# A change to a kernel

A Trainium2 kernel in raw Bass. Each change is traced through the code before it is run; then its result is given, and at the end why.

## The inputs

From the reference program:

~~~python
D_MODEL = 2048
BATCH = 1
SEQ = 256
DEPTH = 1
N_MIXERS = 2
EPS = 1e-6
ML_HEADS = 8
ML_DQK = 128
ML_DV = 256
ML_CHUNK = 64
GATE_CAP = 15.0
SW_HEADS = 32
SW_KV_HEADS = 4
SW_HEAD_DIM = 64
SW_WINDOW = 128
SW_BLOCK = 128
D_FF = 5632
CONV_WIDTH = 3
kernel_name = "hybrid_mlstm_swa_convffn_adaln"
_drawn_inputs = setup_inputs
def setup_inputs(seed: int = 0) -> dict:
    key = jax.random.key(seed)
    ks = jax.random.split(key, 24)
    D, F = D_MODEL, D_FF
    H = ML_HEADS
    ml_in = 2 * H * ML_DQK + 2 * H * ML_DV + 2 * H
    sw_in = (SW_HEADS + 2 * SW_KV_HEADS) * SW_HEAD_DIM
    def nrm(k, shape, scale):
        return jax.random.normal(k, shape, jnp.float32) * scale
    f_bias = jnp.linspace(3.0, 6.0, H, dtype=jnp.float32)
    gate_bias = jnp.concatenate([nrm(ks[4], (H,), 0.1), f_bias + nrm(ks[5], (H,), 0.1)])
    return {
        "x": nrm(ks[0], (BATCH, SEQ, D), 1.0),
        "c": nrm(ks[1], (BATCH, D), 1.0),
        "l0_w_mod": nrm(ks[2], (D, 6 * D), 0.5 * D ** -0.5),
        "l0_b_mod": nrm(ks[3], (6 * D,), 0.01),
        "l0_w_in": nrm(ks[6], (D, ml_in), D ** -0.5),
        "l0_gate_bias": gate_bias,
        "l0_h_norm": 1.0 + nrm(ks[7], (H * ML_DV,), 0.02),
        "l0_w_out": nrm(ks[8], (H * ML_DV, D), (H * ML_DV) ** -0.5),
        "l0_w_up": nrm(ks[9], (D, 2 * F), D ** -0.5),
        "l0_conv_w": nrm(ks[10], (CONV_WIDTH, 2 * F), CONV_WIDTH ** -0.5),
        "l0_conv_b": nrm(ks[11], (2 * F,), 0.01),
        "l0_w_down": nrm(ks[12], (F, D), F ** -0.5),
        "l1_w_mod": nrm(ks[13], (D, 6 * D), 0.5 * D ** -0.5),
        "l1_b_mod": nrm(ks[14], (6 * D,), 0.01),
        "l1_w_qkv": nrm(ks[15], (D, sw_in), D ** -0.5),
        "l1_q_norm": 1.0 + nrm(ks[16], (SW_HEAD_DIM,), 0.02),
        "l1_k_norm": 1.0 + nrm(ks[17], (SW_HEAD_DIM,), 0.02),
        "l1_sinks": nrm(ks[18], (SW_HEADS,), 1.0),
        "l1_w_out": nrm(ks[19], (SW_HEADS * SW_HEAD_DIM, D), (SW_HEADS * SW_HEAD_DIM) ** -0.5),
        "l1_w_up": nrm(ks[20], (D, 2 * F), D ** -0.5),
        "l1_conv_w": nrm(ks[21], (CONV_WIDTH, 2 * F), CONV_WIDTH ** -0.5),
        "l1_conv_b": nrm(ks[22], (2 * F,), 0.01),
        "l1_w_down": nrm(ks[23], (F, D), F ** -0.5),
    }
def setup_inputs(seed=0):
    import zlib
    import numpy as np
    out = dict(_drawn_inputs(seed))
    spreads = {}
    factors = {'l0_b_mod': 4.938, 'l0_h_norm': 78.974, 'l0_conv_b': 87.613}
    for name, (base, spread) in spreads.items():
        noise = np.random.default_rng([zlib.crc32(name.encode()), seed]).standard_normal(out[name].shape)
        drawn = base * np.exp(spread * noise) if base else spread * noise
        out[name] = __import__('jax').numpy.asarray(drawn.astype(out[name].dtype))
    for name, factor in factors.items():
        out[name] = (out[name] * factor).astype(out[name].dtype)
    return out
~~~

## The kernel

This version passes the check below. Parts that the changes do not touch are left out, as marked.

~~~python
import concourse.bass as bass
from concourse import mybir
from contextlib import ExitStack
def hybrid_mlstm_convffn_adaln_kernel(nc, x_d, c_d, w_mod, b_mod, w_in, gate_bias, h_norm, w_out,
                                      w_up, conv_w, conv_b, w_down, out_d):
    f32 = mybir.dt.float32
    f32r = mybir.dt.float32r
    ALU = mybir.AluOpType
    ACT = mybir.ActivationFunctionType
    ds = bass.ds
    P = 128
    SEQ, D = x_d.shape[1], x_d.shape[2]
    TB = SEQ // P
    KT = D // P
    H = gate_bias.shape[0] // 2
    DV = h_norm.shape[0] // H
    DK = (w_in.shape[1] - 2 * H * DV - 2 * H) // (2 * H)
    F = w_down.shape[0]
    FT = F // P
    COL_K, COL_V, COL_O, COL_G = H * DK, 2 * H * DK, 2 * H * DK + H * DV, 2 * H * DK + 2 * H * DV
    EPS, GATE_CAP = 1e-6, 15.0
    QUARTER = 512
    UNIT = D
    HALF = UNIT // 2
    assert (TB, KT, DK, DV, H) == (2, 16, 128, 256, 8) and FT == 44
    K_FIRST = 6
    PAIRS = (K_FIRST // 2, (KT - K_FIRST) // 2)
# ... lines 28 to 31 left out
    STRIPS = len(PASS[0])
    V_PASS1 = STRIPS * PAIRS[0]
    V_VO = V_PASS1 + 4 * PAIRS[1]
    V_OUT = V_PASS1 + STRIPS * PAIRS[1]
    STRIP_COL = {"K": COL_K, "Q": 0, "V": COL_V, "O": COL_O}
# ... lines 37 to 44 left out
    F_TILE = [0, 16, 32]
    OUT_ORDER = [(0, 0), (0, 1), (0, 2), (1, 0), (1, 1), (1, 2), (0, 3), (1, 3)] \
        + [(q, g) for q in (2, 3) for g in range(4)]
# ... lines 48 to 55 stand in the diff
    WIDE = (85, 128)
    MODS_ALONE = 2 * KT
    MOD_SLOT = [V_PASS1 + p for p in (5, 7, 8, 10, 12, 13, 15, 17, 18)] \
        + [V_VO + e for e in (0, 1, 3, 4, 6, 8, 9, 11, 13, 14, 16, 18, 19, 21, 23, 24, 26, 28, 29, 31, 33, 34,
                              36, 38)] \
        + [V_OUT + f for f in (2, 4, 5, 7, 9, 10, 12, 13, 15, 17, 19, 21, 23, 26, 28)]
# ... lines 62 to 72 left out
    GROUP = 3 * P
# ... lines 74 to 77 left out
    with ExitStack() as ctx:
        def sem(name):
            return ctx.enter_context(nc.semaphore(name))
        KB = 1024
        BASE = (nc.sbuf_base + 63) // 64 * 64
        def place(name, shape, offset, dt=f32):
            return nc.alloc_sbuf_tensor_at(name, shape, dt, offset=BASE + offset)
# ... lines 85 to 90 left out
        w_hi = place("w_hi", [P, 4, HALF], 48 * KB, f32r)
        w_lo = place("w_lo", [P, 4, HALF], 64 * KB, f32r)
        acc = place("acc", [P, 2, D], 80 * KB)
        g_bc = place("g_bc", [P, D], 96 * KB)
# ... lines 95 to 100 left out
        mod_wide = place("mod_wide", [P, 2, D], 136 * KB)
# ... lines 102 to 104 left out
        xn0 = place("xn0", [P, TB, D], 152 * KB)
        v = place("v", [P, H, TB, DV + 1], 168 * KB)
        o_lo = place("o_lo", [P, KT * SEQ], 168 * KB, f32r)
        act_lo = place("act_lo", [P, 16 * SEQ], 168 * KB, f32r)
        V_END = 168 * KB + 4 * H * TB * (DV + 1)
# ... lines 110 to 116 stand in the diff
        hn_rows = place("hn_rows", [KT, P], 96 * KB + 512)
        cv_rows = place("cv_rows", [2 * FT, 4, P], 194 * KB)
        weights = place("weights", [P, 384], 104 * KB)
# ... lines 120 to 133 left out
        y_acc = place("y_acc", [P, TB, D], 184 * KB)
        conv_gate = place("conv_gate", [P, 2, SEQ], 80 * KB)
        conv_val = place("conv_val", [P, 2, SEQ], 82 * KB)
        act_full = place("act_full", [P, 2, SEQ], 84 * KB)
        up_sum = place("up_sum", [P, 2, SEQ], 86 * KB)
# ... lines 139 to 145 stand in the diff
        c_wide = place("c_wide", [P, KT // 4 + 1, P], V_END)
        wg_raw = place("wg_raw", [P, KT, 2 * H], tail + 5 * KB)
        m_row = place("m_row", [H, SEQ], tail + 5 * KB)
        ones_row = place("ones_row", [H, SEQ], tail + 4 * KB)
        y_tmp = place("y_tmp", [P, TB, QUARTER], tail + 2 * KB)
        cT = place("cT", [P, KT], tail + 6144)
        hnT = place("hnT", [P, KT], tail + 6208)
        cvT = place("cvT", [P, 4 * 2 * FT], tail + 6272)
        scale_p = place("scale_p", [P, KT], tail + 7680)
        shift_p = place("shift_p", [P, KT], tail + 7744)
        small = place("small", [P, 14, TB], tail + 7808)
        (ss, ms, rstd, den_sq, h_ss, h_ms, minus_half) = (small[:, n, :] for n in range(7))
        gate_b, gate_b15 = small[0:G_ROWS, 11, 0:1], small[0:G_ROWS, 12, 0:1]
        h_scale = small[:, 13, :]
        ps = ctx.enter_context(nc.psum_tensor("ps", [P, 8, 512], f32))
# ... lines 161 to 178 left out
        half_done = sem("half_done")
# ... lines 180 to 186 left out
        colsum_done = sem("colsum_done")
# ... lines 188 to 191 left out
        sc_made = sem("sc_made")
        sq_made = sem("sq_made")
        ms_made = sem("ms_made")
        rstd_made = sem("rstd_made")
        xn_made = sem("xn_made")
        xT_ready = sem("xT_ready")
        xT_copied = sem("xT_copied")
        ss_summed, eps_set = sem("ss_summed"), sem("eps_set")
        raw_gated, y_gated = sem("raw_gated"), sem("y_gated")
        y_last, z_made, diag_made, rstd_row, t_made = (sem("y_last"), sem("z_made"), sem("diag_made"),
                                                       sem("rstd_row"), sem("t_made"))
# ... lines 203 to 214 left out
        rows_summed, rows_copied = sem("rows_summed"), sem("rows_copied")
# ... lines 216 to 221 left out
        exp_made, probs_made, pv_done = sem("exp_made"), sem("probs_made"), sem("pv_done")
        den_sq_made, h_ss_made, h_ms_made = sem("den_sq_made"), sem("h_ss_made"), sem("h_ms_made")
        h_scale_made = sem("h_scale_made")
# ... lines 225 to 231 stand in the diff
        out_stored = sem("out_stored")
        RAW0 = 8
# ... lines 234 to 257 left out
        def last_parts(q, t):
            return [(0, SEQ), (SEQ, QUARTER)] if (q, t) == (3, 1) else [(0, QUARTER)]
# ... lines 260 to 267 left out
        def first_sum(n, k):
            behind = n == 1 and k >= 2
            c0 = (k - 2 if behind else k) * WIDE[n]
# ... lines 271 to 444 left out
        def _(pool):
# ... lines 446 to 459 left out
            def clear_acc(n):
                nc.gpsimd.memset(acc[:, n % 2, :], 0.0).then_inc(acc_cleared, 1)
                pool.wait_ge(acc_cleared, n + 1)
                col = MOD_ORDER[n]
# ... lines 464 to 476 left out
            for n in range(4):
                for j in range(2):
                    src = wg_raw[:, 4 * n:4 * n + 4, j * H:(j + 1) * H]
                    hi = wg[:, n, j, :].rearrange("p (k h) -> p k h", h=H)
                    lo = wg[:, n, 2 + j, :].rearrange("p (k h) -> p k h", h=H)
# ... lines 482 to 490 left out
            def head(h):
                pool.wait_ge(h_ms_made, 2 * h + 2)
                wait_from_1(pool, gated_made, 2 * h)
                nc.gpsimd.tensor_tensor(h_scale, h_ms, minus_half, ALU.pow).then_inc(h_scale_made, 1)
# ... lines 495 to 522 left out
            def add_y(i):
                for t in range(TB):
                    pool.wait_ge(y_scaled, 4 + 2 * i + t + 1)
                    part = x[:, t, ds(i * QUARTER, QUARTER)]
                    nc.gpsimd.tensor_tensor(part, part, y_tmp[:, t, :], ALU.add).then_inc(x_added, 1)
# ... lines 528 to 539 stand in the diff
                        pair = F_TILE[n] + k
                        part = ds((2 * i + k) * SEQ, SEQ)
                        pool.wait_ge(silu_made, 2 * i + pair + 1)
                        pool.wait_ge(conv_done, 4 * i + 2 * pair + 2)
                        nc.gpsimd.tensor_tensor(act_full[:, k, :], conv_gate[:, k, :],
                                                conv_val[:, k, :], ALU.mult).then_inc(prod_made, 1)
                        pool.wait_ge(prod_made, 2 * i + pair + 1)
                        pool.wait_ge(act_hi_made, 2 * i + pair + 1)
                        nc.gpsimd.tensor_tensor(act_lo[:, part], act_full[:, k, :],
                                                act_hi[:, part].bitcast(f32), ALU.subtract)\
                                 .then_inc(pair_done, 1)
                if n == 1:
                    store_gate(1)
                    pool.wait_ge(y_scaled, 4 + 8)
                    spread_gate(1)
        @block.scalar
        def _(act):
            def split_hi(v, plus=0):
# ... lines 558 to 561 left out
                elif v % 2 == 0:
                    act.wait_ge(raw_in[v // 2 % 4], 16 * ((v - V_OUT) // 8 + 1) + 2 * plus)
                if v >= 2 * U_LAST:
                    act.wait_ge(raw_gated, 2 * (v - 2 * U_LAST) + 2)
                nc.scalar.activation(w_hi[:, v % 4, :], raw_half(v), ACT.Copy).then_inc(w_hi_made, 1)
            def first_hi(c):
                act.wait_ge(half_done, V_UP + c - 3)
                if c < 4:
                    act.wait_ge(raw_in[c], 16 * ((V_UP - V_OUT) // 8 + 1))
                nc.scalar.activation(w_hi[:, c % 4, :], raw_half(V_UP + FIRST_HALVES[c]), ACT.Copy)\
                         .then_inc(w_hi_made, 1)
# ... lines 573 to 580 left out
            def sums_of_squares():
                for t in range(TB):
                    nc.scalar.activation(xn0[:, t, :], x[:, t, :], ACT.Square,
                                         accum_out=ss[:, t:t + 1]).then_inc(sq_made, 1)
            def normalise(n):
                act.wait_ge(rstd_made, n + 1)
                for t in range(TB):
                    nc.scalar.activation(xn0[:, t, :], x[:, t, :], ACT.Copy,
                                         scale=rstd[:, t:t + 1]).then_inc(xn_made, 1)
            def copy_xT0():
                for g in range(KT // 2):
                    act.wait_ge(xT_ready, g + 1)
                    nc.scalar.activation(xnT[:, 2 * g:2 * g + 2, :],
                                         ps[:, 4 + g % 4, :].rearrange("p (k t) -> p k t", k=2),
                                         ACT.Copy).then_inc(xT_copied, 1)
# ... lines 596 to 609 left out
            nc.scalar.activation(cT[:], ps[:, 0, 0:KT], ACT.Copy).then_inc(params_made, 1)
            for n in range(2):
                col = MOD_ORDER[n]
# ... lines 613 to 620 left out
            nc.scalar.activation(hnT[:], ps[:, 1, 0:KT], ACT.Copy).then_inc(params_made, 1)
            copy_xT0()
            def scale_shift(n, count, src, out, plus_one):
                act.wait_ge(colsum_done, count)
                if plus_one:
                    nc.scalar.activation(out, src, ACT.Copy, bias=1.0).then_inc(sc_made, 1)
                else:
# ... lines 628 to 634 stand in the diff
            def store_strip(m):
                for b in range(2):
                    nc.scalar.activation(strip_sums(0, m)[b], bank_heads(0, m, b), ACT.Copy)\
                             .then_inc(evac0, 1)
            def seed_strip(m):
                if m == STRIPS:
                    act.wait_ge(evac0, 2 * (STRIPS - 1))
                elif m == STRIPS + 1:
# ... lines 643 to 654 left out
            def gates(e):
# ... lines 656 to 659 left out
                if e == -3:
                    act.wait_ge(g_added, 2)
                    act.wait_ge(gb_scaled, 3)
                    nc.scalar.activation(th[:], g_sum[:], ACT.Tanh, bias=gate_b15,
                                         scale=1.0 / GATE_CAP).then_inc(th_made, 1)
# ... lines 665 to 742 left out
            def attend(e):
# ... lines 744 to 751 left out
                if h is not None:
# ... lines 753 to 756 left out
                    nc.scalar.activation(weights[:, 0:SEQ], m_bc[h][:], ACT.Exp,
                                         bias=a_em[:, 0, h:h + 1], scale=-1.0).then_inc(exp_made, 1)
                    nc.scalar.activation(weights[:, SEQ:SEQ + P], m_bc[h][:, P:SEQ], ACT.Exp,
                                         bias=a_em[:, 1, h:h + 1], scale=-1.0).then_inc(exp_made, 1)
                h = head_at(e, E_PV + 1)
                if h is not None:
# ... lines 763 to 766 left out
                    for t in range(TB):
                        nc.scalar.activation(h_junk[:, t, :], ps[:, 2 + t, 0:DV], ACT.Square,
                                             scale=float(DV) ** -0.5, accum_out=h_ss[:, t:t + 1])\
                                 .then_inc(h_ss_made, 1)
                h = head_at(e, E_HT + 1)
                if h is not None:
                    act.wait_ge(hT_ready, h + 1)
                    for j in range(2):
                        nc.scalar.activation(o_hi[:, (2 * h + j) * SEQ:(2 * h + j + 1) * SEQ],
                                             ps[:, 0, j * SEQ:(j + 1) * SEQ], ACT.Copy,
                                             scale=hnT[:, 2 * h + j:2 * h + j + 1])\
# ... lines 778 to 780 left out
            for p in range(V_VO, V_OUT):
                slot_hi(p)
                if (p - V_VO) % PAIRS[1] == 0:
                    take_strip(STRIPS + 4 + (p - V_VO) // PAIRS[1] - 1)
# ... lines 785 to 790 stand in the diff
                    act.wait_ge(sq_made, TB + 2 * (q - 1) + t + 1)
                nc.scalar.activation(sq_junk[:, t * QUARTER:(t + 1) * QUARTER],
                                     x[:, t, q * QUARTER:(q + 1) * QUARTER], ACT.Square,
                                     scale=float(D) ** -0.5, accum_out=ss_quarter[:, t, q:q + 1])\
                         .then_inc(sq_made, 1)
            def take_z(q):
                act.wait_ge(xT_ready, KT // 2 + q + 1)
                if q == 2:
                    act.wait_ge(mod_done, 2 + 3 * KT)
                for j in range(4):
                    k = 4 * q + j
                    nc.scalar.activation(xnT[:, k, :],
                                         ps[:, 2 + j // 2, (j % 2) * SEQ:(j % 2 + 1) * SEQ],
# ... lines 804 to 818 stand in the diff
                attend(V_OUT + f - V_VO)
                if f == 13:
                    scale_shift(3, 6, turned(1, QUARTER, 4), scale_p[:].rearrange("p (j b) -> p j b", j=4), True)
                    act.wait_ge(sc_made, 6)
                if f == 9:
                    act.wait_ge(scores_made, H)
                    copy_rows(1, 1)
# ... lines 826 to 836 left out
                       .then_inc(cv_in, 16)
            for k in range(KT):
# ... lines 839 to 851 stand in the diff
            def take_y(n, q):
                if n:
                    act.wait_ge(y_seeded, 2 * (4 * (n - 1) + q) + 2)
                for t in range(TB):
                    nc.scalar.activation(y_acc[:, t, q * QUARTER:(q + 1) * QUARTER],
                                         ps[:, 2 * (q % 2) + t, :], ACT.Copy).then_inc(y_taken, 1)
            def seed_y(n, q):
# ... lines 859 to 861 left out
                if n == 2 and q >= 2:
                    act.wait_ge(y_scaled, 4 + 8 + 2 * (q - 2) + 2)
# ... lines 864 to 869 left out
            def take_low(r):
                act.wait_ge(half_done, V_UP + 5 + r)
# ... lines 872 to 875 left out
            def first_tap(r):
                act.wait_ge(up_made, r + 1)
                col = (FT if r % 2 else 0) + r // 2
                nc.scalar.activation((conv_val if r % 2 else conv_gate)[:, r // 2, :], up_sum[:, r % 2, :],
                                     ACT.Identity, bias=cvT[:, ds(col + 3 * 2 * FT, 1)],
                                     scale=cvT[:, ds(col + 2 * 2 * FT, 1)]).then_inc(conv_base, 1)
# ... lines 882 to 898 left out
            for n, tiles in enumerate(CHUNKS):
                with act.Fori(int(n == 0), tiles // 2) as i:
                    for r in range(4):
# ... lines 902 to 904 left out
                        col = 2 * i + (FT if r % 2 else 0) + pair
# ... lines 906 to 918 left out
                        nc.scalar.activation(dst, up_sum[:, r % 2, :], ACT.Identity,
                                             bias=cvT[:, ds(col + 3 * 2 * FT, 1)],
                                             scale=cvT[:, ds(col + 2 * 2 * FT, 1)])\
# ... lines 922 to 943 left out
        def _(dve):
# ... lines 945 to 1118 left out
            def scale_y(yq, unit_end):
                bank = 4 + 2 * (yq % 2)
                dve.wait_ge(half_done, 2 * unit_end + 2)
                dve.wait_ge(g_bc_in, 16)
                for t in range(TB):
                    dve.wait_ge(x_added, 2 * yq + t + 1)
                    nc.vector.tensor_tensor(y_tmp[:, t, :], ps[:, bank + t, :],
                                            g_bc[:, yq * QUARTER:(yq + 1) * QUARTER], ALU.mult)\
                             .then_inc(y_scaled, 1)
            last_cols = slice(3 * QUARTER, 4 * QUARTER)
            def gate_raw(v):
                if v % 2 == 0:
                    dve.wait_ge(raw_in[v // 2 % 4], 16 * ((v - V_OUT) // 8 + 1))
                half = raw_half(v)
                for j in range(2):
                    part = half[:, j * QUARTER:(j + 1) * QUARTER]
                    nc.vector.tensor_tensor(part, part, g_bc[:, last_cols], ALU.mult).then_inc(raw_gated, 1)
            def gate_y():
                dve.wait_ge(g_bc_in, 32)
                dve.wait_ge(y_taken, 2 * 8)
                for t in range(TB):
                    nc.vector.tensor_tensor(y_acc[:, t, last_cols], y_acc[:, t, last_cols],
                                            g_bc[:, last_cols], ALU.mult).then_inc(y_gated, 1)
            def finish_last():
                for t in range(TB):
                    if t == 0:
                        dve.wait_ge(y_last, 2)
                    else:
                        dve.wait_ge(half_done, 2 * N_UNITS)
                    dve.wait_ge(x_added, 2 * 7 + t + 1)
                    for c0, c1 in last_parts(3, t):
                        part = x[:, t, 3 * QUARTER + c0:3 * QUARTER + c1]
                        nc.vector.tensor_tensor(part, part, ps[:, 2 + t, c0:c1], ALU.add).then_inc(x_added, 1)
            def finish(q):
                part = slice(q * QUARTER, (q + 1) * QUARTER)
                dve.wait_ge(g_bc_in, 32)
                for t in range(TB):
                    if t == 0:
                        dve.wait_ge(half_done, 2 * (U_DOWN[2] + 3 * q + 3))
                    dve.wait_ge(x_added, 2 * (4 + q) + t + 1)
                    nc.vector.tensor_tensor(y_tmp[:, t, :], ps[:, 2 * (q % 2) + t, :], g_bc[:, part],
                                            ALU.mult).then_inc(y_scaled, 1)
                    dve.wait_ge(y_scaled, 4 + 2 * (4 + q) + t + 1)
                    nc.vector.tensor_tensor(x[:, t, part], x[:, t, part], y_tmp[:, t, :], ALU.add)\
                             .then_inc(x_added, 1)
            for f in range(31):
                if f < 29:
                    split_lo(V_OUT + f + 3)
                else:
                    first_lo(f - 29)
                attend(V_OUT + f - V_VO)
                if f in (14, 16, 24):
                    q = (14, 16, 24).index(f)
# ... lines 1172 to 1207 stand in the diff
                    normalise(k)
                if k >= 2:
                    shift_lo(k - 2)
# ... lines 1211 to 1215 left out
            def add_g2(tile, plus):
# ... lines 1217 to 1219 left out
                nc.vector.scalar_tensor_tensor(out=acc[:, 1, :], in0=mod_raw[:, 0, :],
                                               scalar=cT[:, ds(tile + plus, 1)], in1=acc[:, 1, :],
                                               op0=ALU.mult, op1=ALU.add).then_inc(mod_done, 1)
            def take_up(n, r, i):
                w, total = 2 * F_TILE[n] + r, up_sum[:, r % 2, :]
                dve.wait_ge(low_taken, 4 * i + w + 1)
                nc.vector.tensor_tensor(total, ps[:, 4 + r, 0:SEQ], total, ALU.add).then_inc(up_made, 1)
            def convolve(n, r, i):
# ... lines 1228 to 1230 left out
                col = 2 * i + (FT if r % 2 else 0) + pair
# ... lines 1232 to 1279 left out
        def _(pe):
            mm = nc.tensor.matmul
# ... lines 1282 to 1290 left out
            def up_unit(u, w, plus=0):
# ... lines 1292 to 1299 left out
                last.then_inc(half_done, 1)
# ... lines 1301 to 1305 left out
                last.then_inc(half_done, 1)
            def b_half(u, half, banks, group, groups, act_hi3, act_lo3, clear=True):
                v = 2 * u + half
                pe.wait_ge(raw_done, RAW0 + v + 1)
                for j in range(2):
                    k = 4 * group + 2 * half + j
                    first, final = k == 0 and clear, k == 4 * groups - 1
                    hi = w_hi[:, v % 4, j * QUARTER:(j + 1) * QUARTER]
                    lo = w_lo[:, v % 4, j * QUARTER:(j + 1) * QUARTER]
                    for t in range(TB):
                        out = ps[:, banks + t, :]
                        s_hi = act_hi3[:, k, t * P:(t + 1) * P]
                        s_lo = act_lo3[:, k, t * P:(t + 1) * P]
                        mm(out, s_hi, hi, start=first, stop=False, skip_group_check=True)
                        mm(out, s_hi, lo, start=False, stop=False, skip_group_check=True)
                        last = mm(out, s_lo, hi, start=False, stop=final, skip_group_check=True)
                last.then_inc(half_done, 1)
            def last_unit(u, banks, k0, act_hi3, act_lo3):
                pe.wait_ge(raw_done, RAW0 + 2 * u + 2)
                for t in range(TB):
                    out = ps[:, banks + t, :]
                    for j in range(4):
                        v, c0 = 2 * u + j // 2, (j % 2) * QUARTER
                        hi, lo = w_hi[:, v % 4, c0:c0 + QUARTER], w_lo[:, v % 4, c0:c0 + QUARTER]
                        s_hi = act_hi3[:, k0 + j, t * P:(t + 1) * P]
                        s_lo = act_lo3[:, k0 + j, t * P:(t + 1) * P]
                        mm(out, s_hi, hi, start=False, stop=False, skip_group_check=True)
                        mm(out, s_hi, lo, start=False, stop=False, skip_group_check=True)
                        last = mm(out, s_lo, hi, start=False, stop=(j == 3), skip_group_check=True)
                        if t and j % 2:
                            last.then_inc(half_done, 1)
                    if t == 0:
                        last.then_inc(y_last, 1)
            def first_in_half():
                bank = strip_banks(0)
                for part in range(3):
                    if part == 0:
                        pe.wait_ge(w_hi_made, 1)
                    if part == 1:
                        pe.wait_ge(raw_done, RAW0 + 1)
                    for k in range(2):
                        if part == 0:
                            pe.wait_ge(hm_hi_made, k + 1)
                        if part == 2:
# ... lines 1350 to 1355 left out
                last.then_inc(half_done, 1)
            def in_half(vh):
                n, m, kp = strip_of(vh)
                bank = strip_banks(m)
                first, final = (0, 2 * PAIRS[0] - 1) if n == 0 else (2 * PAIRS[0], KT - 1)
# ... lines 1361 to 1366 left out
                for i in range(2):
# ... lines 1368 to 1372 left out
                    hi = w_hi[:, vh % 4, i * QUARTER:(i + 1) * QUARTER]
                    lo = w_lo[:, vh % 4, i * QUARTER:(i + 1) * QUARTER]
# ... lines 1375 to 1388 left out
                last.then_inc(half_done, 1)
            def transpose_kq(s):
# ... lines 1391 to 1393 left out
                for i in range(4):
                    f = (H if kind == "Q" else 0) + 4 * j + i
                    for t in range(TB):
                        c0 = (i % 2) * SEQ + t * P
                        last = nc.tensor.transpose(ps[:, i // 2, c0:c0 + P], kq_rows[:, f, t, :],
                                                   ident[:])
                last.then_inc(kqT_ready, 1)
            def column_sums(n, bank, first, last_k, start=True):
                for k in range(first, last_k):
# ... lines 1403 to 1413 stand in the diff
                              acc[:, n % 2, c0:c0 + width], start=True, stop=True)
                return last
            def turn_rows(s, bank, width):
                pe.wait_ge(rows_copied, s + 1)
                for b in range(width // P):
                    last = nc.tensor.transpose(ps[:, bank, b * P:(b + 1) * P],
                                               sum_rows[s][:, b * P:(b + 1) * P], ident[:])
                last.then_inc(colsum_done, 1)
# ... lines 1422 to 1428 left out
            def transpose_x0():
                pe.wait_ge(xn_made, TB)
                pe.wait_ge(params_made, 2)
                for g in range(KT // 2):
# ... lines 1433 to 1439 left out
                    last.then_inc(xT_ready, 1)
            pe.wait_ge(consts_made, 4)
            pe.wait_ge(silu_c, 1)
            nc.tensor.transpose(ps[:, 0, 0:KT], c_rows[:], ident[0:KT, 0:KT]).then_inc(params_T, 1)
            pe.wait_ge(still_made, 1)
            pe.wait_ge(hn_in, 16)
            nc.tensor.transpose(ps[:, 1, 0:KT], hn_rows[:], ident[0:KT, 0:KT]).then_inc(params_T, 1)
# ... lines 1447 to 1478 left out
            def gate_sums(k0):
# ... lines 1480 to 1483 left out
                for k in range(k0, k0 + 2):
                    c0 = k // 4 * 4 * F_ROW0 + k % 4 * H
# ... lines 1486 to 1565 left out
            def transpose_quarter(q):
                pe.wait_ge(x_added, 2 + 2 * q + 2)
                if q:
                    pe.wait_ge(z_made, 4 * q)
                else:
                    pe.wait_ge(gated_made, 2 * H)
                for j in range(4):
                    k = 4 * q + j
                    for t in range(TB):
                        c0 = (j % 2) * SEQ + t * P
                        last = nc.tensor.transpose(ps[:, 2 + j // 2, c0:c0 + P],
                                                   x[:, t, k * P:(k + 1) * P], ident[:])
                last.then_inc(xT_ready, 1)
            for r in range(16):
                q, g = OUT_ORDER[r]
                if g == 0:
                    if q < 2:
                        pe.wait_ge(evac1, 2 * (STRIPS - 1 + q))
                    else:
                        pe.wait_ge(y_scaled, 4 + 2 * (q - 1))
# ... lines 1586 to 1589 left out
                for half in range(2):
                    b_half(U_OUT + r, half, 4 + 2 * (q % 2), g, 4, o_hi3, o_lo3)
                    attend(V_OUT + 2 * r + half - V_VO)
                    if 2 * r + half in (18, 21, 27):
                        transpose_quarter((18, 21, 27).index(2 * r + half))
                    if r == 4 and half == 0:
                        pe.wait_ge(mod_done, 2 + 2 * KT)
                        pe.wait_ge(probs_made, H)
                        tiled_sums(3, 1, [j * QUARTER for j in range(4)], QUARTER).then_inc(rows_summed, 1)
                    elif r == 5 and half == 0:
# ... lines 1600 to 1620 stand in the diff
                    if k == 0:
                        pe.wait_ge(hm_hi_made, KT + 1)
                        for part in range(2):
                            if part == 1:
                                pe.wait_ge(hm_made, KT + 1)
                            for r in range(2):
                                mm(ps[:, 4 + r, part * SEQ:(part + 1) * SEQ], w_hi[:, r, 0:P],
                                   hm[:, 0, part, :], start=(part == 0), stop=False,
# ... lines 1629 to 1635 left out
                    for r in range(2):
                        last = up_lo(r, c + r, k, stop=(k == KT - 1))
                        if k == k0 + KT // 2 - 1:
                            last.then_inc(half_done, 1)
            def unit_half(c, r, k0):
# ... lines 1641 to 1646 left out
                last.then_inc(half_done, 1)
            act_hi3 = act_hi[:].rearrange("p (k t) -> p k t", k=16)
            act_lo3 = act_lo[:].rearrange("p (k t) -> p k t", k=16)
# ... lines 1650 to 1656 stand in the diff
            unit_half(7, 3, KT // 2)
            pe.wait_ge(up_made, 1)
            for n, tiles in enumerate(CHUNKS):
# ... lines 1660 to 1663 left out
                for r in range(tiles):
# ... lines 1665 to 1677 left out
                    if n == 1 and r == 6:
                        pe.wait_ge(mod_done, 2 + 4 * KT)
                        pe.wait_ge(up_made, 2 * F_TILE[2])
                        tiled_sums(5, 4, [j * QUARTER for j in range(4)], QUARTER).then_inc(g_summed, 1)
# ... lines 1682 to 1700 left out
~~~

## The check

Each version is built for the chip and then run in the instruction-level simulator with its race detector on. The run must end, and the outputs must be finite and agree with the reference within bounds. A version can fail by a data race, a semaphore race, a deadlock, NaN or inf, wrong values, a read of memory that it has not written, or a refusal by the build. The simulator fills memory that was never written with NaN and refuses most reads of bytes that still belong to an earlier tile. The race detector takes semaphore waits and drains, with what follows from them, as order. Queue order serves between TensorE's matmuls and transposes, except in the row-tile case below; on another engine it does not order a compute instruction's write after an earlier compute instruction's read, whatever the distance. It also counts as data races, when nothing orders them, two engines on one PSUM bank and 32-partition quadrant, reads included; two matmuls from different row tiles of one tiling mode into one bank and quadrant; and two Pool instructions in which different Q7 cores both read or both write the same 16 partitions, the cores being counted from each operand's start partition. A wait on an engine's compute instruction covers its earlier compute instructions. Most reads of SBUF or PSUM bytes last written under another tensor's name are refused, padding included.

## Change 1, to the kernel above

~~~diff
--- before.py
+++ after.py
@@ -48,8 +48,8 @@
     U_LAST = N_UNITS - CHUNKS[2] // 4
     PAIR0 = F_TILE
     V_UP = 2 * U_UP[0]
-    SUMS_AT = (7, 11)
     FIRST_HALVES = [2 * r for r in range(4)] + [2 * r + 1 for r in range(4)]
+    LAST_BLOCKS = ((0, 0, QUARTER), (1, 0, SEQ), (1, SEQ, QUARTER))
     C_SH1, C_SC1, C_G1, C_SH2, C_SC2, C_G2 = (D * n for n in range(6))
     MOD_ORDER = [C_SC1, C_SH1, C_G1, C_SC2, C_SH2, C_G2]
     M0_COLS, M1_COLS = K_FIRST * P, (KT - K_FIRST) * P
@@ -110,7 +110,7 @@
         kq = place("kq", [P, 2 * H, SEQ], V_END)
         sq_junk = place("sq_junk", [P, TB * QUARTER], 185 * KB)
         kq_rows = kq[:].rearrange("p f (t d) -> p f t d", t=TB)
-        ss_quarter = place("ss_quarter", [P, TB, 5], 192 * KB)
+        ss_quarter = place("ss_quarter", [P, TB, 6], 192 * KB)
         rstd_diag = place("rstd_diag", [P, TB, P], 193 * KB)
         tail = V_END + 16 * KB
         c_rows = place("c_rows", [KT, P], 96 * KB)
@@ -139,7 +139,8 @@
         ident = place("ident", [P, P], tail)
         ones = place("ones", [P, P], tail + 512)
         wg = place("wg", [P, 4, 4, 4 * H], tail + 2 * KB, f32r)
-        sum_rows = [place("sc1_rows", [P, GROUP], tail + 2 * KB), place("sc2_rows", [P, QUARTER], 189 * KB)]
+        sum_rows = [place("sc1_rows", [P, GROUP], tail + 2 * KB), place("sc2_rows", [P, QUARTER], 189 * KB),
+                    place("sh2_rows", [P, QUARTER], 189 * KB)]
         g_rows = [place("g1_rows", [P, QUARTER], 116 * KB), place("g2_rows", [P, QUARTER], 32 * KB)]
         hm_first = place("hm_first", [P, 2, SEQ], tail + 2 * KB)
         still = place("still", [P, 2 * P], tail + KB)
@@ -225,7 +226,7 @@
         hT_ready, tanh_made, sig_made = sem("hT_ready"), sem("tanh_made"), sem("sig_made")
         gated_made, o_hi_made, o_made = sem("gated_made"), sem("o_hi_made"), sem("o_made")
         y_scaled = sem("y_scaled")
-        x_added = sem("x_added")
+        x_added, x_part, y_part = sem("x_added"), sem("x_part"), sem("y_part")
         conv_base, tap1_made = sem("conv_base"), sem("tap1_made")
         silu_made, act_hi_made, prod_made = sem("silu_made"), sem("act_hi_made"), sem("prod_made")
         pair_done = sem("pair_done")
@@ -528,12 +529,15 @@
             for t in range(TB):
                 pool.wait_ge(x_in[t], 32)
             nc.gpsimd.memset(ss_quarter[:, :, 4], EPS).then_inc(eps_set, 1)
+            nc.gpsimd.memset(ss_quarter[:, 0, 5:6], 0.0).then_inc(eps_set, 1)
             with pool.Fori(0, 3) as i:
                 add_y(i)
             pool.wait_ge(colsum_done, 6)
             clear_acc(5)
-            pool.wait_ge(ss_summed, 1)
-            nc.gpsimd.tensor_tensor(rstd, ms, minus_half, ALU.pow).then_inc(rstd_made, 1)
+            for t in range(TB):
+                pool.wait_ge(ss_summed, t + 1)
+                nc.gpsimd.tensor_tensor(rstd[:, t:t + 1], ms[:, t:t + 1], minus_half[:, t:t + 1], ALU.pow)\
+                         .then_inc(rstd_made, 1)
             for n, tiles in enumerate(CHUNKS):
                 with pool.Fori(0, tiles // 2) as i:
                     for k in range(2):
@@ -628,7 +632,7 @@
                     nc.scalar.activation(out, src, ACT.Copy).then_inc(sc_made, 1)
             def copy_rows(s, bank):
                 act.wait_ge(rows_summed, s + 1)
-                nc.scalar.activation(sum_rows[s][:], ps[:, bank, 0:(GROUP, QUARTER)[s]], ACT.Copy)\
+                nc.scalar.activation(sum_rows[s][:], ps[:, bank, 0:(GROUP, QUARTER, QUARTER)[s]], ACT.Copy)\
                          .then_inc(rows_copied, 1)
             def turned(bank, width, groups):
                 return ps[:, bank, :].rearrange("p (b j r) -> p j b r", j=4, r=32)[:, 0:groups, 0:width // P, 0]
@@ -785,6 +789,18 @@
                 if p - V_PASS1 in KQ_COPY:
                     copy_kqT(KQ_COPY.index(p - V_PASS1))
                 attend(p - V_VO)
+            def last_squares(n):
+                t, c0, c1 = LAST_BLOCKS[n]
+                if n == 1:
+                    act.wait_ge(x_part, 1)
+                else:
+                    act.wait_ge(x_added, 2 + 2 * 3 + t + 1)
+                act.wait_ge(sq_made, TB + 2 * 2 + t + 1)
+                col = 3 if n < 2 else 5
+                nc.scalar.activation(sq_junk[:, t * QUARTER + c0:t * QUARTER + c1],
+                                     x[:, t, 3 * QUARTER + c0:3 * QUARTER + c1], ACT.Square,
+                                     scale=float(D) ** -0.5, accum_out=ss_quarter[:, t, col:col + 1])\
+                         .then_inc(sq_made, 1)
             def squares(q, t):
                 act.wait_ge(x_added, 2 + 2 * q + t + 1)
                 if q:
@@ -804,15 +820,17 @@
                                          ACT.Copy, scale=scale_p[:, k:k + 1]).then_inc(z_made, 1)
             for f in range(33):
                 if f == 31:
-                    squares(3, 0)
+                    last_squares(0)
                 if f < 29:
                     slot_hi(V_OUT + f)
+                elif f < 32:
+                    first_hi(f - 29)
                 else:
-                    first_hi(f - 29)
-                if f == 32:
-                    squares(3, 1)
+                    last_squares(1)
+                    copy_rows(2, 1)
+                    last_squares(2)
                     take_z(3)
-                    scale_shift(4, 8, ps[:, 1, 0:SUMS_AT[1]], shift_p[:, 0:SUMS_AT[1]], False)
+                    scale_shift(4, 7, turned(7, QUARTER, 4), shift_p[:].rearrange("p (j b) -> p j b", j=4), False)
                     act.wait_ge(sc_made, 7)
                 if f == 0:
                     take_strip(2 * STRIPS - 1)
@@ -839,13 +857,13 @@
                 act.wait_ge(t_made, k + 1)
                 nc.scalar.activation(hm_hi[:, k, :], xnT[:, k, :], ACT.Identity,
                                      bias=shift_p[:, k:k + 1]).then_inc(hm_hi_made, 1)
+                if k == 4:
+                    first_hi(3)
                 if k in (8, 9):
                     first_hi(k - 4)
                 if k == 7:
-                    scale_shift(4, 9, ps[:, 7, 0:KT - SUMS_AT[1]], shift_p[:, SUMS_AT[1]:KT], False)
                     act.wait_ge(params_T, 3)
                     nc.scalar.activation(cvT[:], ps[:, 6, 0:4 * 2 * FT], ACT.Copy).then_inc(params_made, 1)
-                    act.wait_ge(sc_made, 8)
                     act.wait_ge(params_made, 3)
             first_hi(6)
             first_hi(7)
@@ -1172,36 +1190,50 @@
                     scale_y(q, U_OUT + f // 2 - 1)
                 add_due_mods(V_OUT + f)
             last = slice(3 * QUARTER, 4 * QUARTER)
-            for t in range(TB):
-                if t == 0:
-                    dve.wait_ge(y_last, 1)
-                else:
-                    dve.wait_ge(half_done, V_OUT + 32)
-                dve.wait_ge(x_added, 2 * (3) + t + 1)
-                nc.vector.tensor_tensor(y_tmp[:, t, :], ps[:, 6 + t, :], g_bc[:, last], ALU.mult)\
-                         .then_inc(y_scaled, 1)
-                dve.wait_ge(y_scaled, 4 + 2 * (3) + t + 1)
-                nc.vector.tensor_tensor(x[:, t, last], x[:, t, last], y_tmp[:, t, :], ALU.add)\
-                         .then_inc(x_added, 1)
-            dve.wait_ge(eps_set, 1)
-            dve.wait_ge(sq_made, TB + 4 * TB)
-            nc.vector.reduce_sum(ms, ss_quarter[:], mybir.AxisListType.X).then_inc(ss_summed, 1)
-            dve.wait_ge(rstd_made, 2)
-            for t in range(TB):
+            def mean_square(t):
+                dve.wait_ge(sq_made, TB + 3 * TB + (1, 3)[t])
+                nc.vector.reduce_sum(ms[:, t:t + 1], ss_quarter[:, t, :], mybir.AxisListType.X)\
+                         .then_inc(ss_summed, 1)
+            def diagonal(t):
+                dve.wait_ge(rstd_made, 2 + t)
                 nc.vector.tensor_scalar(rstd_diag[:, t, :], ident[:], rstd[:, t:t + 1], None, ALU.mult)\
                          .then_inc(diag_made, 1)
+            def gate_block(n):
+                t, c0, c1 = LAST_BLOCKS[n]
+                cols = slice(3 * QUARTER + c0, 3 * QUARTER + c1)
+                return nc.vector.tensor_tensor(y_tmp[:, t, c0:c1], ps[:, 6 + t, c0:c1], g_bc[:, cols], ALU.mult)
+            def add_block(n):
+                t, c0, c1 = LAST_BLOCKS[n]
+                cols = slice(3 * QUARTER + c0, 3 * QUARTER + c1)
+                return nc.vector.tensor_tensor(x[:, t, cols], x[:, t, cols], y_tmp[:, t, c0:c1], ALU.add)
+            dve.wait_ge(y_last, 1)
+            dve.wait_ge(x_added, 2 * 3 + 1)
+            gate_block(0).then_inc(y_scaled, 1)
+            dve.wait_ge(y_scaled, 4 + 2 * 3 + 1)
+            add_block(0).then_inc(x_added, 1)
+            dve.wait_ge(half_done, V_OUT + 32)
+            dve.wait_ge(x_added, 2 * 3 + 2)
+            gate_block(1).then_inc(y_part, 1)
+            dve.wait_ge(y_part, 1)
+            add_block(1).then_inc(x_part, 1)
+            dve.wait_ge(eps_set, 2)
+            mean_square(0)
+            gate_block(2).then_inc(y_scaled, 1)
+            dve.wait_ge(y_scaled, 4 + 2 * 3 + 2)
+            add_block(2).then_inc(x_added, 1)
+            diagonal(0)
+            mean_square(1)
+            diagonal(1)
             def normalise(k):
                 dve.wait_ge(z_made, k + 1)
                 nc.vector.tensor_tensor(xnT[:, k, :], xnT[:, k, :], ps[:, 0, 0:SEQ], ALU.mult)\
                          .then_inc(t_made, 1)
             def shift_lo(k):
-                if k == SUMS_AT[1]:
-                    dve.wait_ge(sc_made, 8)
                 dve.wait_ge(hm_hi_made, KT + k + 1)
                 nc.vector.scalar_tensor_tensor(out=hm_lo[:, k, :], in0=xnT[:, k, :],
                                                scalar=shift_p[:, k:k + 1], in1=hm_hi[:, k, :].bitcast(f32),
                                                op0=ALU.add, op1=ALU.subtract).then_inc(hm_made, 1)
-            dve.wait_ge(rstd_row, 1)
+            dve.wait_ge(rstd_row, TB)
             dve.wait_ge(sc_made, 7)
             for k in range(KT + 2):
                 if k < KT:
@@ -1403,11 +1435,6 @@
                     last = mm(ps[:, bank, k:k + 1], acc[:, n % 2, k * P:(k + 1) * P],
                               ones[:, 0:1], start=start, stop=True, skip_group_check=not start)
                 last.then_inc(colsum_done, 1)
-            def wide_sums(n, bank, at, first, last_k):
-                for k in range(first, last_k):
-                    last = mm(ps[:, bank, at + k - first:at + k - first + P],
-                              acc[:, n % 2, k * P:(k + 1) * P], ones[:], start=True, stop=True)
-                last.then_inc(colsum_done, 1)
             def tiled_sums(n, bank, starts, width):
                 for j, c0 in enumerate(starts):
                     last = mm(ps[32 * j:32 * (j + 1), bank, 0:width], ones[:, 0:32],
@@ -1600,21 +1627,34 @@
                         turn_rows(1, 1, QUARTER)
             pe.wait_ge(mod_done, 2 + 3 * KT)
             pe.wait_ge(sc_made, 6)
-            wide_sums(4, 1, 0, 0, SUMS_AT[0])
-            transpose_quarter(3)
-            wide_sums(4, 1, SUMS_AT[0], *SUMS_AT)
-            pe.wait_ge(diag_made, 2)
+            tiled_sums(4, 1, [j * QUARTER for j in range(4)], QUARTER).then_inc(rows_summed, 1)
+            def transpose_last(t, first, count):
+                for j in range(first, first + count):
+                    c0 = (j % 2) * SEQ + t * P
+                    last = nc.tensor.transpose(ps[:, 2 + j // 2, c0:c0 + P],
+                                               x[:, t, (12 + j) * P:(13 + j) * P], ident[:])
+                return last
+            def spread_root(t):
+                pe.wait_ge(diag_made, t + 1)
+                mm(ps[:, 0, t * P:(t + 1) * P], ones[:], rstd_diag[:, t, :], start=True, stop=True)\
+                    .then_inc(rstd_row, 1)
+            pe.wait_ge(z_made, 12)
+            pe.wait_ge(x_added, 2 + 2 * 3 + 1)
+            transpose_last(0, 0, 4)
+            pe.wait_ge(x_part, 1)
+            transpose_last(1, 0, 2)
+            pe.wait_ge(x_added, 2 + 2 * 3 + 2)
+            transpose_last(1, 2, 2).then_inc(xT_ready, 1)
+            pe.wait_ge(y_scaled, 4 + 8)
+            turn_rows(2, 7, QUARTER)
             pe.wait_ge(o_made, 2 * H)
-            for t in range(TB):
-                last = mm(ps[:, 0, t * P:(t + 1) * P], ones[:], rstd_diag[:, t, :], start=True, stop=True)
-            last.then_inc(rstd_row, 1)
-            pe.wait_ge(y_scaled, 4 + 8)
-            wide_sums(4, 7, 0, SUMS_AT[1], KT)
+            spread_root(0)
             pe.wait_ge(cv_in, 32)
             for j in range(4):
                 last = nc.tensor.transpose(ps[:, 6, j * 2 * FT:(j + 1) * 2 * FT], cv_rows[:, j, :],
                                            ident[0:2 * FT, 0:2 * FT])
             last.then_inc(params_T, 1)
+            spread_root(1)
             def two_units(c, k0):
                 pe.wait_ge(raw_done, RAW0 + V_UP + c + 2)
                 for k in range(k0, k0 + KT // 2):
@@ -1650,7 +1690,7 @@
             two_units(0, 0)
             pe.wait_ge(params_made, 3)
             unit_half(2, 2, 0)
-            pe.wait_ge(sc_made, 8)
+            pe.wait_ge(sc_made, 7)
             unit_half(3, 3, 0)
             two_units(4, KT // 2)
             unit_half(6, 2, KT // 2)
~~~

### Trace

1. Hunks, in order.
 - Constants: `SUMS_AT` goes, and `LAST_BLOCKS` = (t0, 0..512), (t1, 0..256), (t1, 256..512) arrives.
 - `ss_quarter` grows from 5 to 6 columns at 192 KB.
 - `sum_rows[2]` = `sh2_rows`, at 189 KB over `sc2_rows`.
 - New semaphores `x_part`, `y_part`.
 - Pool: a second `eps_set` memset, and the pow split per t.
 - `copy_rows`: a third width.
 - ACT: `last_squares(0..2)`, `copy_rows(2, 1)`, and `scale_shift(4, 7, turned(7,...))`. `first_hi(3)` moves to k == 4, and the second shift copy is removed.
 - DVE: the last quarter is split into three blocks, with a per-t mean and diagonal. The `rstd_row` wait becomes TB, and the `sc_made` 8 wait goes.
 - PE: `wide_sums` is replaced by `tiled_sums(4, 1)` plus `turn_rows(2, 7)`. Transposes are split, `spread_root` is per t, and the `sc_made` wait goes from 8 to 7.

2. Space. `ss_quarter` takes 2·6·4 = 48 bytes at 192 KB, and `rstd_diag` starts at 193 KB. `sq_junk` is 185 to 189 KB, `sh2_rows` 189 to 191 KB. V_END is 168 KB + 16448 bytes, so `ss_quarter` begins 8128 bytes into `kq`. Both the old 40 and the new 48 bytes lie in row f = 7 (960..1008 of 1024). The added bytes have the same former owner as the column 4 bytes, and the new memset stands right behind the old one. Closed.

3. Who fills each `ss_quarter` byte? Quarters 0..2 come from `squares`. Column 3 comes from `last_squares(0)` for t0 and `last_squares(1)` for t1. Column 4 is EPS. Column 5 is the memset 0.0 for t0 and `last_squares(2)` for t1. Each row has six written values, and EPS is counted once. `dve.wait_ge(eps_set, 2)` covers both memsets. The `sq_made` base is TB = 2, plus 6 for q 0..2 = 8. `last_squares` makes it 9, 10, 11, and `mean_square` waits 2+6+1 = 9 and 2+6+3 = 11. Exact.

4. Does the junk output race? `last_squares(0)` waits `sq_made` 7 (squares(2,0)). The other two wait 8 (squares(2,1)) and write disjoint halves of t1. Closed.

5. `x_added` numbers. The passing code's `squares` waits show a base of 2. Pool's `add_y(0..2)` brings it to 8, `add_block(0)` to 9, `add_block(2)` to 10. Can `dve.wait_ge(x_added, 2 * 3 + 2)` = 8 be met by Pool's 7th plus DVE's own increment? `add_block(0)` follows `y_last` 1. PE gives that in the last out unit, after `transpose_quarter(2)` at half 27, which waits `x_added` 2+4+2 = 8. So Pool's eighth is already ordered before. No semaphore race. The later `finish` waits see the same total of 10.

6. `y_scaled`: base 4 plus 6 = 10, then `gate_block(0)` gives 11 and `gate_block(2)` 12. The waits are 11 and 12. `gate_block(1)` uses `y_part` and is read after `y_part` 1. `y_tmp[:, 1]` was last read by Pool's eighth `x_added`, which is waited for. `spread_gate(1)` waits 12, and a wait on a DVE instruction covers the earlier blocks, so `g_bc` is safe.

7. PSUM banks 6 and 7. `gate_block(0)` reads bank 6 after `y_last` while PE writes bank 7: different banks. Blocks 1 and 2 read bank 7 after `half_done` V_OUT+32. `turn_rows(2, 7)` writes bank 7 only after `pe.wait_ge(y_scaled, 4 + 8)`. ACT reads it after `colsum_done` 7, and PE's next use, `unit_half(3, 3, 0)`, stands behind `sc_made` 7. The cv transposes in bank 6 also follow `y_scaled` 12. The Trainium skill's bank × quadrant rule is met.

8. Bank 1. `tiled_sums(4, 1)` is behind `sc_made` 6, the last ACT read of `turned(1,...)`. It writes partitions 32j..32j+31 × 512 columns for j = 0..3, so the copy reads nothing unwritten. These are column tiles over the whole K, not row tiles. `rows_summed` goes to 3, and the copy waits s+1 = 3. PE's following `rows_copied` wait of 3 orders reuse of the bank.

9. `sh2_rows` over `sc2_rows`: ACT overwrites after `scale_shift(3, 6, ...)` saw `colsum_done` 6, which comes after PE read `sc2_rows`. The reader names `sum_rows[2]`, the name that was written. Closed.

10. Layout: `turned(7, QUARTER, 4)` picks column b·128+32j, which holds the sum for column 512j+128b+p. `shift_p` viewed as (j b) gives k = 4j+b. All 16 columns are filled, so dropping the k ≥ 11 wait is sound: DVE waits `sc_made` 7. `colsum_done` is 6, then 7 from `turn_rows`, and the wait asks 7.

11. Transposes. PE waits `z_made` 12, then `x_added` 9 for t0, `x_part` for t1 blocks 12 and 13 (columns 1536..1791, exactly block 1), and `x_added` 10 for the rest. `xT_ready` reaches 8+4 = 12, as `take_z(3)` asks.

12. Bank 0: `spread_root(0)` and `(1)` both use start=True. The Trainium skill's PSUM page says the start flag clears bits, not data, and neither matmul accumulates, so columns 0..127 survive. DVE reads after `rstd_row` 2. The earlier use is closed by `o_made` 2H.

13. `rstd`: Pool writes column t after `ss_summed` t+1, with `rstd_made` 2 and 3. `diagonal(t)` waits 2+t. `mean_square(1)` writes `ms[:, 1]`, disjoint from the `ms[:, 0]` that Pool may read. All operands are SBUF and the passing code runs the same pow on Pool, so Pool is legal.

14. Cycle search.
 - ACT `last_squares(0)` needs DVE block 0, which needs PE's `y_last`. DVE `mean_square(0)` needs only that.
 - ACT `last_squares(1)` needs `x_part`, issued by DVE before `mean_square(0)`. `copy_rows(2, 1)` needs PE sums issued before any wait on the new blocks.
 - PE `turn_rows` needs the copy and `gate_block(2)`. The latter needs `sq_made` 9.
 - ACT `last_squares(2)` needs `add_block(2)`. `diagonal(0)` needs Pool behind `colsum_done` 6.
 - `take_z(3)` needs the transposes, and `scale_shift` needs `turn_rows`. `spread_root(1)` needs `sq_made` 11, issued before `take_z(3)`. No cycle.

15. `first_hi(3)` after k == 4: it waits `half_done` V_UP, already reached. DVE's matching `first_lo(3)` is in left-out lines. If it stood before `normalise(4)` it would close a cycle through `t_made` 5. The printed lines do not show this. PE's first consumer is `unit_half(3, 3, 0)`, after `two_units(0, 0)`, which reads neither.

16. Later reuse by `y_acc` (184 to 200 KB) and `conv_gate` (over `acc[:, 0]`): the new reads of `sh2_rows`, `rstd_diag` and `acc` are PE's, before `half_done`. `ss_quarter` and junk flow through `sq_made` 11 and `diag_made` to PE. Ordered.

17. No fault follows from the printed lines. The riskiest new access is the write of bank 7 by `turn_rows(2, 7)`, closed by `pe.wait_ge(y_scaled, 4 + 8)`. The remaining risk is the unseen place of `first_lo(3)`. The forecast is a pass.

Verdict before the run: it passes the check (chance of passing: 83 in 100).

### Result

The version passed the check.

## Why change 1 passed

A near version failed with a data race:

~~~text
PsumBankConflict: PSUM bank conflict (core 0): DVE READ(ps) and the earlier PE WRITE(ps) both use PSUM bank 7, partitions 0-31, and nothing orders them: the earlier instruction is PE instruction #1836 and engine DVE is only synchronized with PE instructions through #1824.
Prior Instruction I-6673 :  PE Matmult out=[dt.float32@ps_set+3840:[[4096, 128], [1, 256]]] in=[dt.float32r@w_hi_59_set+3840:[[4096, 128], [1, 256]], dt.float32r@o_lo_80_set+3968:[[4096, 128], [1, 128]]] start_tensor_calc=False stop_tensor_calc=True tile_size=(128, 128) tile_position=(0, 0)  update:S[half_done]++1
[cut]
~~~

From that version to this one (the hunks that bear on the fault; one other is left out):

~~~diff
--- before.py
+++ after.py
@@ -1212,5 +1212,6 @@
             dve.wait_ge(y_scaled, 4 + 2 * 3 + 1)
             add_block(0).then_inc(x_added, 1)
-            dve.wait_ge(y_last, 2)
+            dve.wait_ge(half_done, V_OUT + 32)
+            dve.wait_ge(x_added, 2 * 3 + 2)
             gate_block(1).then_inc(y_part, 1)
             dve.wait_ge(y_part, 1)
@@ -1218,5 +1219,4 @@
             dve.wait_ge(eps_set, 2)
             mean_square(0)
-            dve.wait_ge(half_done, V_OUT + 32)
             gate_block(2).then_inc(y_scaled, 1)
             dve.wait_ge(y_scaled, 4 + 2 * 3 + 2)
@@ -1355,9 +1355,9 @@
             def last_unit(u, banks, k0, act_hi3, act_lo3):
                 pe.wait_ge(raw_done, RAW0 + 2 * u + 2)
-                for n, (t, b0, b1) in enumerate(LAST_BLOCKS):
-                    out = ps[:, banks + t, b0:b1]
+                for t in range(TB):
+                    out = ps[:, banks + t, :]
                     for j in range(4):
                         v, c0 = 2 * u + j // 2, (j % 2) * QUARTER
-                        hi, lo = w_hi[:, v % 4, c0 + b0:c0 + b1], w_lo[:, v % 4, c0 + b0:c0 + b1]
+                        hi, lo = w_hi[:, v % 4, c0:c0 + QUARTER], w_lo[:, v % 4, c0:c0 + QUARTER]
                         s_hi = act_hi3[:, k0 + j, t * P:(t + 1) * P]
                         s_lo = act_lo3[:, k0 + j, t * P:(t + 1) * P]
@@ -1365,7 +1365,7 @@
                         mm(out, s_hi, lo, start=False, stop=False, skip_group_check=True)
                         last = mm(out, s_lo, hi, start=False, stop=(j == 3), skip_group_check=True)
-                        if n == 2 and j % 2:
+                        if t and j % 2:
                             last.then_inc(half_done, 1)
-                    if n < 2:
+                    if t == 0:
                         last.then_inc(y_last, 1)
             def first_in_half():
~~~

The easiest place to break is splitting t1 of the last output quarter into two column blocks that both lie in PSUM bank 7. `gate_block(1)` reads columns 0 to 255, and PE must have finished the whole bank first. Here `dve.wait_ge(half_done, V_OUT + 32)` stands before it, so all PE writes of t1 are complete. `gate_block(0)` may start on `y_last` 1, because it reads bank 6 while PE writes bank 7.

The near version split the matmuls by `LAST_BLOCKS` as well. It let `gate_block(1)` start on `y_last` 2, with the `half_done` wait only before `gate_block(2)`. The message names a PE write at `ps_set+3840`, 256 wide: 7·512 + 256, the third of the `LAST_BLOCKS`, which is the second half of bank 7. DVE was synchronized through PE #1824 and the write is #1836. The 12 from #1825 to #1836 are that block's four j times three matmuls. The DVE read is not printed, but between the waits on `y_last` 2 and on `half_done` only `gate_block(1)` reads `ps`. Its columns are disjoint from the write, but the bank and quadrant are the same.

The check counts that as a race, and the Trainium skill's PSUM page says different columns of one bank × quadrant still collide. The later waits hold too: bank 7 is rewritten by `turn_rows(2, 7, QUARTER)` only after `y_scaled` 12.

On a chip. No chip run of this version is shown, and a pass in the simulator leaves that open.

The trace in hindsight. The forecast was right. Step 7 decided it: bank 6 is read while bank 7 is written, and blocks 1 and 2 wait for `half_done` V_OUT+32, exactly the order that the near version lacked. Step 17 named the `turn_rows(2, 7)` write as riskiest, while the near run failed on the DVE read of bank 7, which step 7 had also closed. The recounts of `sq_made` 9 and 11, `x_added` 9 and 10, and `y_scaled` 11 and 12 agree with the code. Step 14 is too narrow where it says that `mean_square(0)` needs only that: in the DVE queue it also stands behind `half_done` V_OUT+32 and `eps_set` 2. That adds no cycle, because PE and Pool issue those before their waits on the new blocks. Step 15 rested on the left-out place of `first_lo(3)`; the pass settles that no deadlock arises there. Step 16 leaned partly on left-out waits, and the pass settles those for the checker.

To carry over. When a consumer of matmul output is split into column blocks to start earlier, check that its wait covers every PE write to that bank and quadrant that does not itself wait for the read, and not only the columns it reads.
